# A change to a kernel

A Trainium2 kernel in Tile. Each change is traced through the code before it is run; then its result is given, and at the end why.

## The inputs

From the reference program:

~~~python
D_MODEL = 1024
BATCH = 1
SEQ = 256
DEPTH = 2
CTX_LEN = 256
GRID_W = 64
HEAD_DIM = 64
BRANCH_W = D_MODEL // 2
ATT_HEADS = BRANCH_W // HEAD_DIM
ATT_KV_HEADS = 2
ATT_GROUP = ATT_HEADS // ATT_KV_HEADS
WINDOW = 128
BLOCK = 128
ROPE_BASE = 10000.0
NEG_INF = -1e30
RWKV_HEADS = BRANCH_W // HEAD_DIM
RWKV_W = RWKV_HEADS * HEAD_DIM
W_LORA = 64
A_LORA = 64
G_LORA = 128
DECAY_SCALE = 0.606531
GN_EPS = 64e-5
S5_W = BRANCH_W
S5_GROUP_CH = 16
S5_GROUPS = S5_W // S5_GROUP_CH
S5_STATE = 64
D_FF = 2816
FFN_RES = 0.5
N_BRANCH = 3
N_MOD = 9
ALPHA = (2.0 * DEPTH) ** 0.25
BETA = (8.0 * DEPTH) ** -0.25
LN_EPS = 1e-6
ATT_Q = ATT_HEADS * HEAD_DIM
ATT_KV = ATT_KV_HEADS * HEAD_DIM
ATT_IN = ATT_Q + 2 * ATT_KV
RWKV_IN = 3 * RWKV_W + 2 * W_LORA + A_LORA + G_LORA
N_IN = ATT_IN + RWKV_IN + S5_W + N_BRANCH * D_MODEL
F32 = jnp.float32
kernel_name = 'hybrid_dit_gqa_rwkv7_s5_block'
~~~

The reference program's inputs, by name, type and shape:

~~~text
x: float32 [1, 256, 1024]
c: float32 [1, 1024]
ctx: float32 [1, 256, 1024]
c_ctx: float32 [1024]
w_ada: float32 [2, 1024, 9216]
b_ada: float32 [2, 9216]
ln_g: float32 [2, 3, 1024]
ln_b: float32 [2, 3, 1024]
ffn_w_in: float32 [2, 2, 1024, 5632]
ffn_w_out: float32 [2, 2, 2816, 1024]
w_in: float32 [2, 1024, 6208]
attn_sink: float32 [2, 8]
rwkv_mu: float32 [2, 1856]
rwkv_w0: float32 [2, 2, 512]
rwkv_w2: float32 [2, 2, 64, 512]
rwkv_a0: float32 [2, 512]
rwkv_a2: float32 [2, 64, 512]
rwkv_g2: float32 [2, 128, 512]
rwkv_k_k: float32 [2, 512]
rwkv_k_a: float32 [2, 512]
rwkv_r_k: float32 [2, 8, 64]
rwkv_gn_g: float32 [2, 512]
rwkv_gn_b: float32 [2, 512]
s5_a_re: float32 [2, 2, 32, 64]
s5_a_im: float32 [2, 2, 32, 64]
s5_log_step: float32 [2, 2, 32]
s5_b_re: float32 [2, 32, 64, 16]
s5_b_im: float32 [2, 32, 64, 16]
s5_c_re: float32 [2, 32, 16, 64]
s5_c_im: float32 [2, 32, 16, 64]
s5_d: float32 [2, 512]
s5_glu_w: float32 [2, 512, 512]
s5_glu_b: float32 [2, 512]
branch_proj: float32 [2, 3, 512, 1024]
w_out: float32 [2, 1024, 1024]
~~~

## The kernel

This version passes the check below. Parts that the changes do not touch are left out, as marked.

~~~python
import math
from contextlib import ExitStack, nullcontext
import numpy as np
import concourse.bass as bass
import concourse.tile as tile
from concourse import mybir
from concourse._compat import with_exitstack
F32 = mybir.dt.float32
F32R = mybir.dt.float32r
AF = mybir.ActivationFunctionType
ALU = mybir.AluOpType
PSUM = bass.MemoryType.PSUM
DRAM = bass.MemoryType.DRAM
D = 1024
SEQ = 256
DEPTH = 2
DFF = 2816
NF = DFF // 128
ALPHA = (2.0 * DEPTH) ** 0.25
FFN_RES = 0.5
LN_EPS = 1e-6
P = 128
HIGH = 300
WB, NWA = (3, 3, 3), 5
TAIL, NFIRST, AHEAD = 14, 5, 600
EARLY = ("AR", "BK", "bo", "v", "tm", "glo")
class Ctx:
    def __init__(self, ctx, tc):
        self.tc, self.nc = tc, tc.nc
        nc = self.nc
        self.cp = ctx.enter_context(tc.tile_pool(name="consts", bufs=1))
        self.wp = self.pool(ctx, "w")
        self.up = ctx.enter_context(tc.tile_pool(name="u", bufs=16))
        self.tp = ctx.enter_context(tc.tile_pool(name="tiny", bufs=2))
        self.dp = ctx.enter_context(tc.tile_pool(name="dram", bufs=1, space=DRAM))
        self.uid = 0
        self.mm = None
    def pool(self, es, name, bufs=1):
        return es.enter_context(self.tc.tile_pool(name=name, bufs=bufs, reuse_waits="tile"))
    def pools(self, es, name, slots, wbufs=None):
        self.sp = self.pool(es, f"s_{name}", slots)
        self.more_weights(es, name, wbufs)
    def more_weights(self, es, name, bufs):
        self.wps, self.wi = [(self.wp, WB)], 0
        if bufs:
            self.wps.append((self.pool(es, f"w_{name}"), bufs))
    def psum(self, es, name, nacc, nwide=0):
        self.ps = es.enter_context(self.tc.tile_pool(name=f"ps_{name}", bufs=3, space=PSUM, reuse_waits="tile"))
        self.nacc, self.nwide, self.ntmp = nacc, nwide, 8 - nacc - 2 * nwide
    def wide(self):
        return self.ps.tile([P, 2, 512], F32, name=self.n("pw"), tag="pw", bufs=self.nwide)
    def q(self, tag, bufs):
        return self.qp.tile([P, 512], F32, name=self.n(tag), tag=tag, bufs=bufs)
    def s(self, tag, bufs, dtype=F32):
        pool = self.ep if tag in EARLY else self.sp
        return pool.tile([P, 512], dtype, name=self.n(tag), tag=tag, bufs=bufs)
    def late(self, base, tag="late", bufs=12):
        return self.sp.tile([P, 512], F32, name=self.n(base), tag=tag, bufs=bufs)
    def load_x(self, src, after=None):
        nc, xt = self.nc, []
        for i in range(4):
            xt.append([self.late("x") for _ in range(2)])
            if src[i] is not None:
                for h in range(2):
                    nc.sync.dma_start(xt[i][h], src[i][:, h * 512:h * 512 + 512])
        return xt
    def uslot(self, dtype=F32R, base="u"):
        return self.up.tile([P, 512], dtype, name=self.n(base), tag="u")
    def n(self, base):
        self.uid += 1
        return f"{base}_{self.uid}"
    def slot(self, dtype=F32, base="s"):
        return self.sp.tile([P, 512], dtype, name=self.n(base), tag="s")
    def big(self, n, base):
        return self.sp.tile([P, n], F32, name=self.n(base), tag=base, bufs=1)
    def acc(self):
        return self.ps.tile([P, 512], F32, name=self.n("acc"), tag="acc", bufs=self.nacc)
    def tmp(self):
        return self.ps.tile([P, 512], F32, name=self.n("pt"), tag="pt", bufs=self.ntmp)
    def split_w(self, src, ahead=0):
        with self.tc.high_priority(offset=ahead) if ahead else nullcontext():
            return self.split(src, ahead and self.wi % 2)
    def split(self, src, aside):
        nc = self.nc
        pool, bufs = self.wps[self.wi % len(self.wps)]
        self.wi += 1
        raw, hi, lo = (pool.tile([P, 512], dt, name=self.n(tag), tag=tag, bufs=b)
                       for tag, dt, b in zip(("wr", "wh", "wl"), (F32, F32R, F32R), bufs))
        nc.sync.dma_start(raw.rearrange("p (k n) -> p k n", k=src.shape[1]), src)
        nc.scalar.copy(hi, raw)
        (nc.gpsimd if aside else nc.vector).tensor_tensor(lo, raw, hi.bitcast(F32), ALU.subtract)
        return hi, lo
    def columns(self, w, c, n=P, ahead=0):
        v = w.rearrange("(k p) n -> p k n", p=P)
        out, step = [], 512 // n
        for k0 in range(0, v.shape[1], step):
            hi, lo = self.split_w(v[:, k0:k0 + step, c:c + n], ahead)
            out += [(hi[:, i * n:i * n + n], lo[:, i * n:i * n + n]) for i in range(step)]
        return out
    def mm3(self, ps, wh, wl, xh, xl, first, last):
        nc = self.nc
        with self.tc.issue_after(self.mm) if first and self.mm is not None else nullcontext():
            nc.tensor.matmul(ps, wh, xh, start=first, stop=False)
        nc.tensor.matmul(ps, wh, xl, start=False, stop=False)
        i = nc.tensor.matmul(ps, wl, xh, start=False, stop=last)
        if last:
            self.mm = getattr(i, "ins", i)
    def sum(self, ps, ws, xs):
        for i, (w, x) in enumerate(zip(ws, xs)):
            self.mm3(ps, *w, *x, i == 0, i == len(ws) - 1)
    def rsqrt(self, out, var, eps):
        nc = self.nc
        shape = list(out.shape)
        t = self.tp.tile(shape, F32, name=self.n("rs"), tag="rs")
        e = self.tp.tile(shape, F32, name=self.n("re"), tag="re")
        nc.vector.tensor_scalar(t, var, eps, None, ALU.add)
        nc.gpsimd.memset(e, -0.5)
        nc.gpsimd.tensor_tensor(out, t, e, ALU.pow)
def ada(k, w_ada_l, b_ada_l, cond, groups, dst, rows_dram):
    nc = k.nc
    for chunks in groups:
        ps = k.tmp()
        n = len(chunks)
        m = 32 * n
        bt = k.sp.tile([P, 512], F32, name=k.n("mb"), tag="mb", bufs=1)
        for ci, ch in enumerate(chunks):
            nc.sync.dma_start(bt[32 * ci:32 * ci + 32, :],
                              b_ada_l[ch * 512:(ch + 1) * 512].rearrange("(o n) -> o n", o=1).broadcast_to([32, 512]))
        for kk in range(8):
            for ci, ch in enumerate(chunks):
                w = k.sp.tile([P, 512], F32, name=k.n("wa"), tag="wa", bufs=NWA)
# ... lines 132 to 136 left out
        nc.vector.tensor_tensor(rows[:m], ps[:m], bt[:m], ALU.add)
        for ci, ch in enumerate(chunks):
            nc.sync.dma_start(rows_dram[:, ch * 512:(ch + 1) * 512], rows[32 * ci:32 * ci + 2, :])
        pt = k.tmp()
        for i in range(4):
            nc.tensor.transpose(pt[:, i * P:i * P + m], rows[:m, i * P:(i + 1) * P], k.ident[:m, :m])
        for ci, ch in enumerate(chunks):
            nc.vector.tensor_copy(dst[:, :, ch * 4:ch * 4 + 4].rearrange("p s i -> p i s"),
                                  pt.rearrange("p (i c) -> p i c", i=4)[:, :, 32 * ci:32 * ci + 2])
        yield
def ln_stats(k, halves):
    nc = k.nc
    st = k.tp.tile([P, 2, 6], F32, name=k.n("bs"), tag="bs", bufs=4)
    for i, h in enumerate(halves):
        nc.vector.bn_stats(st[:, i, :], h)
    return ln_aggr(k, st)
def ln_aggr(k, st):
    nc = k.nc
    ag = k.tp.tile([P, 2], F32, name=k.n("ag"), tag="ag", bufs=4)
    nc.vector.bn_aggr(ag, st)
    r = k.tp.tile([P, 1], F32, name=k.n("rstd"), tag="rstd", bufs=4)
    k.rsqrt(r, ag[:, 1:2], LN_EPS)
    return ag, r
class Modulate:
    def __init__(self, k, mods, shift, scale):
        self.k, self.mods, self.shift = k, mods, shift
        self.u = [k.uslot() for _ in range(8)], [k.uslot() for _ in range(8)]
        self.sc1 = k.tp.tile([P, 2, 8], F32, name=k.n("sc1"), tag="sc1")
        k.nc.vector.tensor_scalar(self.sc1, mods[:, :, scale * 8:scale * 8 + 8], 1.0, None, ALU.add)
    def stream(self, s, xt):
        k, nc = self.k, self.k.nc
        nrm = []
        for t in xt:
            ag, r = ln_stats(k, t)
            nb = k.tp.tile([P, 1], F32, name=k.n("nb"), tag="nb", bufs=4)
            nc.vector.scalar_tensor_tensor(nb, ag[:, 0:1], -1.0, r, ALU.mult, ALU.mult)
            nt = [k.slot(base="nrm") for _ in range(2)]
            for h in range(2):
                nc.scalar.activation(nt[h], t[h], AF.Identity, bias=nb, scale=r)
            nrm.append(nt)
        return lambda: self.features(s, nrm)
    def features(self, s, nrm):
        k, nc = self.k, self.k.nc
        sl = slice(s * 256, s * 256 + 256)
        for f in range(8):
            pt = k.tmp()
            for j in range(2):
                nc.tensor.transpose(pt[:, j * P:(j + 1) * P], nrm[j][f // 4][:, (f % 4) * P:(f % 4 + 1) * P], k.ident)
            hi, lo = self.u[0][f][:, sl], self.u[1][f][:, sl]
            sc, sh = self.sc1[:, s, f:f + 1], self.mods[:, s, self.shift * 8 + f:self.shift * 8 + f + 1]
            v = k.sp.tile([P, 256], F32, name=k.n("v"), tag="v", bufs=2)
            nc.scalar.activation(hi, pt[:, :256], AF.Identity, bias=sh, scale=sc)
            if f % 2:
                nc.scalar.activation(v, pt[:, :256], AF.Identity, bias=sh, scale=sc)
            else:
                nc.vector.tensor_scalar(v, pt[:, :256], sc, sh, ALU.mult, ALU.add)
            nc.gpsimd.tensor_tensor(lo, v, hi.bitcast(F32), ALU.subtract)
def bcast_rows(k, src_row, base, halves=(0, 1)):
    out = []
    for h in halves:
        t = k.late(base, *(("gate", 2) if base == "gate" else ()))
        k.nc.scalar.dma_start(t, src_row[h * 512:(h + 1) * 512].rearrange("(o n) -> o n", o=1).broadcast_to([P, 512]))
        out.append(t)
    return out
class Residual:
    def __init__(self, k, xt, gates, g_row, b_row, res):
        self.k, self.xt, self.res = k, xt, res
        self.gates = {(s, h): bcast_rows(k, gates[s], "gate", (h,))[0] for h in range(2) for s in range(len(gates))}
        self.g = bcast_rows(k, g_row, "g_bc")
        self.b = bcast_rows(k, b_row, "b_bc")
        self.st = {}
    def half(self, i, h, ps):
        k, nc = self.k, self.k.nc
        t = k.slot(base="rt")
        nc.vector.scalar_tensor_tensor(t, ps, self.res, self.gates[i // 2, h], ALU.mult, ALU.mult)
        x = self.xt[i][h]
        nc.vector.scalar_tensor_tensor(x, x, ALPHA, t, ALU.mult, ALU.add)
        if i not in self.st:
            self.st[i] = k.tp.tile([P, 2, 6], F32, name=k.n("rbs"), tag="rbs", bufs=6)
        nc.vector.bn_stats(self.st[i][:, h, :], x)
    def finish(self, i):
        k, nc = self.k, self.k.nc
        ag, r = ln_aggr(k, self.st[i])
        for h in range(2):
            x = self.xt[i][h]
            nc.vector.scalar_tensor_tensor(x, x, ag[:, 0:1], self.g[h], ALU.subtract, ALU.mult)
            nc.vector.scalar_tensor_tensor(x, x, r, self.b[h], ALU.mult, ALU.add)
def first_sums(k, w, cols, u, nstream, then):
    k.more_weights(None, None, None)
    sums = [k.acc() for _ in cols]
    for c, ps in zip(cols, sums):
        k.sum(ps[:, :256], k.columns(w, c, ahead=AHEAD), [(h[:, :256], l[:, :256]) for h, l in zip(*u)])
    if then:
        with k.tc.issue_after(k.mm):
            then()
    return sums
def other_sums(k, w, cols, u, sums):
    for c, ps in zip(cols, sums):
        k.sum(ps[:, 256:], k.columns(w, c), [(h[:, 256:], l[:, 256:]) for h, l in zip(*u)])
        yield ps
FFN_COLS = [part * DFF + f * P for f in range(NF) for part in range(2)]
def ffn(k, first, side, before, mods, mrows, base, w1, w2, g_row, b_row, u, close, nstream=2):
    nc = k.nc
    ntok = 256 * nstream
    hh, hl, sums = [], [], {}
    def elementwise(f):
        g, v = (sums.pop(2 * f + part) for part in range(2))
        sg = k.slot(base="sg")
        nc.scalar.activation(sg[:, :ntok], g[:, :ntok], AF.Silu)
        nc.vector.tensor_tensor(sg[:, :ntok], sg[:, :ntok], v[:, :ntok], ALU.mult)
        h_hi, h_lo = k.slot(F32R, "hh"), k.slot(F32R, "hl")
        nc.scalar.copy(h_hi[:, :ntok], sg[:, :ntok])
        nc.gpsimd.tensor_tensor(h_lo[:, :ntok], sg[:, :ntok], h_hi.bitcast(F32)[:, :ntok], ALU.subtract)
        hh.append(h_hi)
        hl.append(h_lo)
        side(f)
    ready = other_sums(k, w1, FFN_COLS, u, first) if nstream > 1 else iter(first)
    for i, c in enumerate(FFN_COLS):
        sums[i] = next(ready) if i < len(first) else drain(gemm_T(k, u, w1, c, ntok))
        if i % 2:
            elementwise(i // 2)
    xt = before()
    gates = [mrows[s, (base + 2) * D:(base + 3) * D] for s in range(nstream)]
    r = Residual(k, xt, gates, g_row, b_row, FFN_RES)
    return down(k, r, hh, hl, w2, nstream, close)
def down(k, r, hh, hl, w, nstream, close):
    nc = k.nc
    wv = w.rearrange("(f p) n -> p f n", p=P)
    nf, nt = len(hh), 2 * nstream
    accs, count = {}, {}
    def load(h, f, ahead=0):
        return k.split_w(wv[:, f:f + 1, h * 512:h * 512 + 512], ahead)
    def products(ws, h, f, tiles):
        for i in tiles:
            n = count[i, h] = count.get((i, h), 0) + 1
            if n == 1:
                accs[i, h] = k.acc()
            tk, ps = slice(i * P, (i + 1) * P), accs[i, h]
            nc.tensor.matmul(ps, hh[f][:, tk], ws[0], start=n == 1, stop=False)
            nc.tensor.matmul(ps, hh[f][:, tk], ws[1], start=False, stop=False)
            nc.tensor.matmul(ps, hl[f][:, tk], ws[0], start=False, stop=n == nf)
        for i in tiles:
            if count[i, h] == nf:
                r.half(i, h, accs[i, h])
    todo = [(h, f) for h in range(2) for f in range(nf)]
    ntail = min(TAIL, 2 * nf) if nstream > 1 else 0
    for t in todo[:2 * nf - ntail]:
        products(load(*t), *t, range(nt))
    tail, kept = todo[2 * nf - ntail:], {}
    for s in range(nstream):
        if s:
            n = len(k.wps) * min(b[1] for _, b in k.wps)
            tail = tail[-n:] + [t for h in (1, 0) for t in tail[:-n] if t[0] == h]
            kept = {t: kept[t] for t in tail[:n]}
        for t in tail:
            if t not in kept:
                kept[t] = load(*t, AHEAD)
            products(kept[t], *t, (2 * s, 2 * s + 1))
        for i in (2 * s, 2 * s + 1):
            r.finish(i)
        then = close(s, r.xt[2 * s:2 * s + 2])
        if then and s < nstream - 1:
            then()
    return then
ATT_IN = 768
DECAY = 0.606531
GN_EPS = 64e-5
C = 64
NCH = 8
PF = dict(mu=0, w0=15, a0=23, kk=27, ka=31, rk=35, gg=39, gb=43, d=47, gl=51)
NPF = 55
def load_pf(k, l, a):
    nc = k.nc
    rows = k.tp.tile([NPF, P], F32, name=k.n("pfr"), tag="pfr", bufs=1)
    v = lambda ap: ap.rearrange("(r p) -> r p", p=P)
    mu = a["rwkv_mu"][l]
    q = [(0, 13, v(mu[0:1664])), (13, 1, v(mu[1664:1792])), (14, 1, v(mu[1728:1856])),
         (15, 8, a["rwkv_w0"][l].rearrange("d (r p) -> (d r) p", p=P)),
         (23, 4, v(a["rwkv_a0"][l])), (27, 4, v(a["rwkv_k_k"][l])), (31, 4, v(a["rwkv_k_a"][l])),
         (35, 4, a["rwkv_r_k"][l].rearrange("(r h) p -> r (h p)", h=2)),
         (39, 4, v(a["rwkv_gn_g"][l])), (43, 4, v(a["rwkv_gn_b"][l])), (47, 4, v(a["s5_d"][l])), (51, 4, v(a["s5_glu_b"][l]))]
    for r, n, ap in q:
        nc.scalar.dma_start(rows[r:r + n, :], ap)
    pt = k.tmp()
    nc.tensor.transpose(pt[:, :NPF], rows, k.ident[:NPF, :NPF])
    pf = k.tp.tile([P, NPF + 19], F32, name=k.n("pf"), tag="pf", bufs=2)
# ... lines 323 to 327 left out
def drain(g):
    while True:
        try:
            next(g)
        except StopIteration as e:
            return e.value
def gemm_T(k, u, w, c, tok=512):
    nc = k.nc
    uh, ul = u
    ws = k.columns(w, c)
    ps = k.acc()
    for kk in range(8):
        k.mm3(ps[:, :tok], *ws[kk], uh[kk][:, :tok], ul[kk][:, :tok], kk == 0, kk == 7)
        if kk % 2 and kk < 7:
            yield tok / 400
    return ps
def shift_mix(k, ps, pf, row, ns=2, tag=None):
    nc = k.nc
    zm = k.qp.tile([P, 2, 258], F32, name=k.n("zm"), tag="zm", bufs=1)
    nc.gpsimd.memset(zm[:, :, 0:1], 0.0)
    nc.gpsimd.memset(zm[:, :, 257:258], 0.0)
    p2 = ps.rearrange("p (s t) -> p s t", s=2)[:, :ns]
    nc.scalar.activation(zm[:, :ns, 1:257], p2, AF.Copy, scale=pf[:, NPF + row:NPF + row + 1])
    o = (k.s if tag[0] in ("v", "glo") else k.q)(*tag)
    o2 = o.rearrange("p (s t) -> p s t", s=2)[:, :ns]
    nc.vector.scalar_tensor_tensor(o2, p2, pf[:, row:row + 1], zm[:, :ns, 0:256], ALU.mult, ALU.add)
    nc.gpsimd.tensor_tensor(o2, o2, zm[:, :ns, 2:258], ALU.add)
    return o
class Rwkv:
    def __init__(self, k, l, a, u, w_in, pf, ctx_out):
        self.k, self.l, self.a, self.u, self.w, self.pf, self.ctx_out = k, l, a, u, w_in, pf, ctx_out
        self.ns = 1 + ctx_out
        self.tok = 256 * self.ns
        self.yd = k.dp.tile([512, 512], F32, name=k.n("rwy"), tag=f"rwy{l}")
    def common(self):
        k, nc, u, pf, tok = self.k, self.k.nc, self.u, self.pf, self.tok
        ps = yield from gemm_T(k, u, self.w, ATT_IN + 1536)
        self.wlo = shift_mix(k, ps, pf, 12, tag=("lo", 2))
        nc.scalar.activation(self.wlo, self.wlo, AF.Tanh)
        ps = yield from gemm_T(k, u, self.w, ATT_IN + 1664)
        self.alo = shift_mix(k, ps, pf, 13, tag=("lo", 2))
        ps = yield from gemm_T(k, u, self.w, ATT_IN + 1728, tok)
        self.glo = shift_mix(k, ps, pf, 14, self.ns, tag=("glo", 1))
        nc.scalar.activation(self.glo[:, :tok], self.glo[:, :tok], AF.Sigmoid)
    def col(self, name, i):
        c = PF[name] + i
        return self.pf[:, c:c + 1]
    def prep(self, p, res):
        k, nc, pf, tok, ns = self.k, self.k.nc, self.pf, self.tok, self.ns
        cs = slice(p * P, (p + 1) * P)
        lw = k.qp.tile([P, 2, P], F32, name=k.n("lw"), tag="lw", bufs=2)
# ... lines 379 to 383 left out
        zr = yield from gemm_T(k, self.u, self.w, ATT_IN + p * P, tok)
        r = shift_mix(k, zr, pf, p, ns, tag=("z", 2))
        yield
        zv = yield from gemm_T(k, self.u, self.w, ATT_IN + 1024 + p * P)
# ... lines 388 to 413 left out
        AR, BK = [], []
        pc = k.tp.tile([P, 2, NCH], F32, name=k.n("pc"), tag="pc", bufs=2)
        ch = lambda ap: ap.rearrange("p (n c) -> p n c", c=C)
        for d in range(2):
# ... lines 418 to 433 left out
            for st in range(2):
# ... lines 435 to 440 left out
                A, B = k.s("AR", 8), k.s("BK", 4)
# ... lines 442 to 451 left out
                ar[st], bk[st] = A, B
            AR.append(ar)
            BK.append(bk)
            yield
        res.update(AR=AR, BK=BK, pc=pc, v=v, bonus=bonus, p=p)
    def front(self, pr):
        k, nc = self.k, self.k.nc
        AR, BK = pr["AR"], pr["BK"]
        G = [[k.sp.tile([P, 8, 128], F32, name=k.n("G"), tag="G", bufs=8) for _ in range(2)] for _ in range(2)]
# ... lines 461 to 474 left out
        sysd = k.dp.tile([2, 16, 64, 64], F32, name=k.n("sysd"), tag="sysd", bufs=2)
# ... lines 476 to 478 left out
        A = k.sp.tile([P, 16, 16], F32, name=k.n("sysA"), tag="sysA", bufs=1)
# ... lines 480 to 483 left out
        T = k.sp.tile([P, 2, 16, 16], F32, name=k.n("sysT"), tag="sysT", bufs=1)
        prd = k.sp.tile([P, 225], F32, name=k.n("sysP"), tag="sysP", bufs=1)
# ... lines 486 to 499 left out
        X0 = k.sp.tile([P, 2, 16, C], F32, name=k.n("X0"), tag="X0", bufs=1)
# ... lines 501 to 503 left out
        for _ in range(4):
            yield 2
    def back(self, pr):
        k, nc = self.k, self.k.nc
        BK, Gv, X0 = pr["BK"], pr["G"], pr["X0"]
        BT, Z = [], []
        for st in range(2):
            for n2 in range(2):
                z = k.s("Z", 4)
                for d in range(2):
# ... lines 514 to 536 left out
                    yield 1
                Z.append(z)
            bt = []
            for h in range(2):
# ... lines 541 to 546 left out
                nc.scalar.copy(t, pb)
                bt.append(t)
                yield 1
            BT.append(bt)
        mb = lambda m: m[:, None, :].broadcast_to([P, 8, C])
        u8 = lambda ap: ap.rearrange("p (u c) -> p u c", c=C)
        X2T = [None, None]
        def mm(lhs, rhs):
            ps = k.tmp()
            for j in range(8):
                for h in range(2):
                    rows = slice(64 * h, 64 * h + 64)
                    nc.tensor.matmul(ps[rows, j * C:(j + 1) * C], lhs(j, h, rows), rhs[rows, j * C:(j + 1) * C],
                                     start=True, stop=True)
            return ps
        def double(st):
            LT = lambda j, h, rows: Gv(8 * st + j, 1 - h)[rows, 0:64]
# ... lines 564 to 586 left out
    def chain(self, pr):
        k, nc = self.k, self.k.nc
        AR, G = pr["AR"], pr["G"]
        o = pr["o"] = k.s("o", 1)
        S = None
        for st in range(2):
            out = st == 1 or self.ctx_out
            for n in range(4):
                Z = pr["Z"][2 * st + n // 2].rearrange("p (n d h c) -> p n d h c", n=2, d=2, h=2)[:, n % 2]
                BT = lambda d, h: pr["BT"][st][h][:, (2 * n + d) * C:(2 * n + d) * C + C]
                u0 = 8 * st + 2 * n
                py = k.tmp()
                for d in range(2):
                    for h in range(2):
                        rows, opp = slice(64 * h, 64 * h + 64), slice(64 - 64 * h, 128 - 64 * h)
                        o_ = py[opp, d * C:(d + 1) * C]
                        if S is not None:
                            nc.tensor.matmul(o_, AR[d][st][rows, n * 128:n * 128 + C], S[rows, d * C:(d + 1) * C],
                                             start=True, stop=False)
                        nc.tensor.matmul(o_, G(u0 + d, h)[rows, 0:64], Z[rows, d, h], start=S is None, stop=True)
                yield 1.5
                Y = k.sp.tile([P, 128], F32, name=k.n("Y"), tag="Y", bufs=2)
# ... lines 609 to 616 left out
                for h in range(2):
                    rows = slice(64 * h, 64 * h + 64)
                    src = pu[rows, :128].rearrange("p (d c) -> p d c", d=2)
                    if h:
                        nc.vector.tensor_scalar(Z[rows, :, 1 - h], src, -1.0, None, ALU.mult)
                    else:
                        nc.scalar.mul(Z[rows, :, 1 - h], src, -1.0)
                yield 1.5
                last = st == 1 and n == 3
                Sn = None
                if not last:
# ... lines 628 to 632 left out
                    Sn = k.sp.tile([P, 128], F32, name=k.n("S"), tag="S", bufs=2)
                    add = pst[:, :128]
                    if S is not None:
                        nc.vector.tensor_tensor(Sn, S, add, ALU.add)
                        add = Sn
# ... lines 638 to 659 left out
                S = Sn
                yield 1.5
    def finish(self, pr):
        k, nc, p, n = self.k, self.k.nc, pr["p"], self.tok
        o = pr["o"]
        pm = k.tmp()
        nc.tensor.matmul(pm[:, :n], k.ones_bd, o[:, :n], start=True, stop=True)
        dv = k.s("tm", 2)
        nc.vector.scalar_tensor_tensor(dv[:, :n], pm[:, :n], -1.0 / 64, o[:, :n], ALU.mult, ALU.add)
        nc.scalar.activation(o[:, :n], dv[:, :n], AF.Square)
        pv = k.tmp()
        nc.tensor.matmul(pv[:, :n], k.ones_bd, o[:, :n], start=True, stop=True)
        nc.scalar.activation(o[:, :n], pv[:, :n], AF.Sqrt, bias=k.epsgn, scale=1.0 / 64)
        nc.vector.reciprocal(o[:, :n], o[:, :n])
        nc.vector.tensor_tensor(dv[:, :n], dv[:, :n], o[:, :n], ALU.mult)
        nc.vector.tensor_scalar(dv[:, :n], dv[:, :n], self.col("gg", p), self.col("gb", p), ALU.mult, ALU.add)
        nc.gpsimd.tensor_tensor(dv[:, :n], dv[:, :n], pr["bonus"][:, :n], ALU.add)
        lg = k.sp.tile([P, P], F32, name=k.n("lg"), tag="lg", bufs=1)
        nc.sync.dma_start(lg, self.a["rwkv_g2"][self.l][:, p * P:(p + 1) * P])
        pg = k.tmp()
        nc.tensor.matmul(pg[:, :n], lg, self.glo[:, :n], start=True, stop=True)
        nc.vector.tensor_tensor(dv[:, :n], dv[:, :n], pg[:, :n], ALU.mult)
        nc.sync.dma_start(self.yd[p * P:(p + 1) * P, :n], dv[:, :n])
    def first(self):
        pr = self.pr = [{} for _ in range(4)]
        yield from self.common()
        yield from self.prep(0, pr[0])
        yield from self.front(pr[0])
        for p in range(2):
            yield from both(self.back(pr[p]), self.prep(p + 1, pr[p + 1]))
            yield from both(self.chain(pr[p]), self.front(pr[p + 1]))
            self.finish(pr[p])
            yield
        yield from both(self.back(pr[2]), self.prep(3, pr[3]))
    def last(self):
        pr = self.pr
        yield from both(self.chain(pr[2]), self.front(pr[3]))
        self.finish(pr[2])
        yield from self.back(pr[3])
        yield from self.chain(pr[3])
        self.finish(pr[3])
        yield
def both(a, b):
    for c in a:
        next(b, None)
        yield c
    yield from b
def split_slot(k, v, n=512):
    nc = k.nc
    hi, lo = k.uslot(), k.uslot()
    nc.scalar.copy(hi[:, :n], v[:, :n])
    nc.gpsimd.tensor_tensor(lo[:, :n], v[:, :n], hi.bitcast(F32)[:, :n], ALU.subtract)
    return hi, lo
def rwkv_consts():
    s = np.arange(128)[:, None] % 64
    t = np.arange(64)[None, :]
    gm = np.concatenate([(s < t), (s <= t)], 1)
    m16 = (s // 32 == t // 32) & (s // 16 % 2 == 1) & (t // 16 % 2 == 0)
    m32 = (s >= 32) & (t < 32)
    ob = (np.arange(128)[:, None] // 64 == np.arange(128)[None, :] // 64)
    anti = s + t == 63
    sm = np.broadcast_to((np.arange(512) % 64 != 0)[None, :], (128, 512))
    return [("ident", np.eye(128)), ("gmask", gm), ("m16", m16), ("m32", m32), ("ones_bd", ob), ("anti", anti), ("scanmask", sm)]
def setup_consts(k, arr, table):
    nc = k.nc
    n = arr.shape[1]
    t = k.cp.tile([P, n], F32, name="cst", tag="cst")
# ... lines 727 to 731 left out
    k.eps12 = k.cp.tile([P, 1], F32, name="eps12", tag="eps12")
    nc.vector.memset(k.eps12, 1e-12)
    k.sysr = [k.dp.tile([2, 64, 32, 64], F32, name=f"sysr{i}", tag=f"sysr{i}") for i in range(2)]
    k.epsgn = k.cp.tile([P, 1], F32, name="epsgn", tag="epsgn")
    nc.vector.memset(k.epsgn, GN_EPS)
L5 = 8
TWO_PI_A = 6.28125
TWO_PI_B = 0.0019350051879882812
TWO_PI_C = 3.019916050561733e-07
RND = 12582912.0
def cmul(nc, e, orr, oi, ar, ai, br, bi, t):
    e.tensor_tensor(orr, ar, br, ALU.mult)
    e.tensor_tensor(t, ai, bi, ALU.mult)
    e.tensor_tensor(orr, orr, t, ALU.subtract)
    e.tensor_tensor(oi, ar, bi, ALU.mult)
    e.tensor_tensor(t, ai, br, ALU.mult)
    e.tensor_tensor(oi, oi, t, ALU.add)
SIN_C = (-0.16666666663883212, 0.008333332769329755, -0.00019841086683807944, 2.75364713121978e-06, -2.4080340105632404e-08)
COS_C = (-0.49999999963991615, 0.04166665936941333, -0.0013888651845764064, 2.4774592409462825e-05, -2.6297764843283154e-07)
EXP_C = (0.5000000013514746, 0.16666666719306192, 0.04166646426204711, 0.008333298345011732, 0.0013933726919490616, 0.0001989938983899484)
def horner(V, out, z, cs):
    V.tensor_scalar(out, z, cs[-1], None, ALU.mult)
    for c in cs[-2::-1]:
        V.scalar_tensor_tensor(out, out, c, z, ALU.add, ALU.mult)
def precise_exp(k, out, x, t1, t2, t3):
    V = k.nc.vector
# ... lines 758 to 769 left out
def s5_tables(k, l, a, res):
    nc = k.nc
    tab = k.dp.tile([P, 32, 5, 128], F32, name=k.n("s5tab"), tag=f"s5tab{l}")
    slot = k.late
# ... lines 774 to 776 left out
    are, aim, mag, th, t1, t2, lr, li = (n6[:64, i] for i in range(8))
# ... lines 778 to 780 left out
    dt = k.tp.tile([64, 1], F32, name=k.n("dt"), tag="dt")
# ... lines 782 to 784 left out
    V, G = nc.vector, nc.gpsimd
    s1 = [k.tp.tile([64, 1], F32, name=k.n("dts"), tag=f"dts{i}") for i in range(3)]
# ... lines 787 to 832 left out
    lo = 1
# ... lines 834 to 844 left out
    for x, src in enumerate((pr, pi)):
# ... lines 846 to 855 left out
    for x, src in ((Br, "s5_b_re"), (Bi, "s5_b_im")):
# ... lines 857 to 860 left out
    CT = []
    for src in ("s5_c_re", "s5_c_im"):
# ... lines 863 to 872 left out
    ed = k.dp.tile([32, 16, 240], F32, name=k.n("s5ed"), tag="s5ed")
    def twice(x, g):
        lhs = k.tp.tile([P, 2, 16], F32, name=k.n("s5l"), tag="l", bufs=6)
        G.tensor_copy(lhs, v3(x)[:, g:g + 1].broadcast_to([P, 2, 16]))
        return lhs.rearrange("p x c -> p (x c)")
# ... lines 878 to 900 left out
        ws = halves(wt)
# ... lines 902 to 909 left out
    def convolution(g0, wo):
        nci = k.tp.tile([P, 2, 16], F32, name=k.n("nci"), tag="l", bufs=6)
# ... lines 912 to 926 left out
        for gi in range(2):
            nc.scalar.dma_start(ed[g0 + gi], e[32 * gi:32 * gi + 16, :240])
    def transposed(g0, ws):
        pt = k.tmp()
        for i in range(4):
            nc.tensor.transpose(pt[:, i * 128:i * 128 + 128], ws[:, i * 128:i * 128 + 128], k.ident)
        nc.scalar.copy(ws, pt)
        for x in range(2):
            nc.sync.dma_start(tab[:, g0:g0 + 2, 1 + x, :], ws[:, x * 256:x * 256 + 256].rearrange("p (g c) -> p g c", g=2))
    done = None
    for g0 in range(0, 34, 2):
# ... lines 938 to 948 left out
class S5:
    def __init__(self, k, l):
        self.k, self.l = k, l
        self.ud = k.dp.tile([8, 512, 64], F32, name=k.n("s5u"), tag="s5u", bufs=1)
        self.yd = k.dp.tile([8, 512, 64], F32, name=k.n("s5y"), tag="s5y", bufs=1)
    def put_u(self, q, ps):
        k, nc = self.k, self.k.nc
        s = k.q("st", 2)
        nc.scalar.copy(s.rearrange("p (t j) -> p t j", t=8), ps.rearrange("p (j t) -> p t j", t=8))
        nc.sync.dma_start(self.ud[:, q * 128:q * 128 + 128, :].rearrange("t p j -> p t j"), s.rearrange("p (t j) -> p t j", t=8))
    def drive(self, tab):
        k, nc = self.k, self.k.nc
        U = k.big(2048, "s5U")
# ... lines 962 to 967 left out
        for blk in range(4):
            gs = slice(blk * 8, blk * 8 + 8)
            ps = k.wide()
            for x in range(2):
                w = k.qp.tile([P, 1024], F32, name=k.n("s5w"), tag="s5w", bufs=3)
# ... lines 973 to 982 left out
    def states(self):
        k, V, x4 = self.k, self.k.nc.vector, self.x4
        l8 = k.l8[self.l]
        for i in range(1, 64):
            t = k.sp.tile([P, 2, 2, 32], F32, name=k.n("s5st"), tag="s5st", bufs=2)
# ... lines 988 to 994 left out
        for blk in range(4):
            n4 = k.sp.tile([P, 1024], F32, name=k.n("s5N"), tag="s5N", bufs=4).rearrange("p (x g j) -> p x g j", x=2, j=64)
# ... lines 997 to 1001 left out
            k.nc.gpsimd.memset(n4[b, :, :, 63:64], 0.0)
            self.n4.append(n4)
        yield
    def read(self, tab):
        k, nc = self.k, self.k.nc
        Y = self.X[:, :2048]
        for blk in range(4):
# ... lines 1009 to 1011 left out
            for gi in range(8):
                if gi == 0:
                    w = []
                    for i in (0, 3, 4):
                        w.append(k.sp.tile([P, 1024], F32, name=k.n("s5r"), tag="s5r", bufs=4))
                        nc.sync.dma_start(w[-1].rearrange("p (g c) -> p g c", g=8), tab[:, blk * 8:blk * 8 + 8, i, :])
                o = ps[:, gi * 64:gi * 64 + 64]
                ws = [t[:, gi * 128:gi * 128 + 128] for t in w]
                nc.tensor.matmul(o, ws[0], self.u3[:, blk * 8 + gi], start=True, stop=False)
                nc.tensor.matmul(o, ws[1], self.n4[blk][:, 0, gi], start=False, stop=False)
                nc.tensor.matmul(o, ws[2], self.n4[blk][:, 1, gi], start=False, stop=True)
            nc.scalar.copy(Y[:, blk * 512:blk * 512 + 512], ps)
            yield 5
# ... lines 1025 to 1029 left out
    def gelu(self, pf):
        k, nc = self.k, self.k.nc
        ge = []
        for q in range(4):
# ... lines 1034 to 1041 left out
            nc.scalar.activation(g.rearrange("p (j t) -> p t j", t=8), t3(yq), AF.Gelu_apprx_tanh)
            ge.append(g)
        return ge
    def glu(self, a, pf, ge, n):
        k, nc, l = self.k, self.k.nc, self.l
        gw = []
        for q in range(4):
            t = k.q("gw", 4)
            nc.sync.dma_start(t, a["s5_glu_w"][l][q * P:(q + 1) * P])
            gw.append(t)
        for q in range(4):
            ps = k.acc()
# ... lines 1054 to 1059 left out
NEG = -8e30
def att_consts():
    d = np.arange(128)
    R = np.zeros((128, 128), np.float32)
# ... lines 1064 to 1078 left out
class Attention:
    def __init__(self, k, l, a, zd, acst, ctx_out):
        self.k, self.l, self.a, self.zd, self.acst, self.ctx_out = k, l, a, zd, acst, ctx_out
        self.yd = k.dp.tile([512, 512], F32, name=k.n("atty"), tag=f"atty{l}")
    def load(self, i, n=512):
        t = self.k.q("attz", 4)
        self.k.nc.sync.dma_start(t[:, :n], self.zd[i * P:(i + 1) * P, :n])
        return t
    def rope(self, t):
        k, nc, cst = self.k, self.k.nc, self.cst
        q = t[:, :256]
        pr = k.wide()[:, 0, :256]
        nc.tensor.matmul(pr, cst["rot"], q, start=True, stop=True)
        s = k.q("rope", 2)
        nc.vector.tensor_tensor(s[:, :256], pr, cst["sin"], ALU.mult)
        nc.gpsimd.tensor_tensor(q, q, cst["cos"], ALU.mult)
        nc.gpsimd.tensor_tensor(q, q, s[:, :256], ALU.add)
    def run(self):
# ... lines 1097 to 1099 left out
        for c, t in ((0, ct[0]), (512, ct[1])):
            w = min(512, self.acst[0].shape[1] - c)
            nc.scalar.dma_start(t[:, :w], self.acst[0][:, c:c + w])
        off = 0
        for name, w in self.acst[1]:
            cst[name] = ct[off // 512][:, off % 512:off % 512 + w]
            off += w
        key, vz = self.load(4), self.load(5)
        sk = k.tp.tile([P, 2, 8], F32, name=k.n("sk"), tag="sk")
        nc.scalar.dma_start(sk[:, 0], a["attn_sink"][l].rearrange("(o h) -> o h", o=1).broadcast_to([P, 8]))
# ... lines 1110 to 1121 left out
        for p in range(4):
            q = self.load(p, nq * P)
            self.rope(q)
            kv = p // 2
            py = k.tmp()
            hs = slice(2 * p, 2 * p + 2)
            for qt in range(nq):
# ... lines 1129 to 1139 left out
                st = k.tp.tile([P, 4, 2], F32, name=k.n("ast"), tag="ast", bufs=4)
                nc.vector.reduce_max(st[:, 0], ps[:, :, :nk], mybir.AxisListType.X)
                nc.vector.scalar_tensor_tensor(st[:, 1], st[:, 0], -0.125, sk[:, 1, hs], ALU.mult, ALU.min)
                pt = [k.q("ap", 6) for _ in range(2)]
                for h in range(2):
# ... lines 1145 to 1163 left out
            yield
def weave(k, main, filler, ratio, drain=True, ahead=HIGH):
    due = 0.0
    while True:
        with k.tc.high_priority(offset=ahead):
            c = next(main, StopIteration)
        if c is StopIteration:
            break
        due += ratio * (1.0 if c is None else c)
        while due > 0:
            c = next(filler, StopIteration)
            if c is StopIteration:
                break
            due -= 1.0 if c is None else c
    if drain:
        for _ in filler:
            pass
class Merge:
    def __init__(self, k, l, a, gd, tok):
        self.k, self.l, self.a, self.gd, self.tok, self.m = k, l, a, gd, tok, []
    def load(self, yd):
        k = self.k
        for p in range(4):
            t = k.q("yu", 3)
            k.nc.sync.dma_start(t[:, :self.tok], yd[p * P:(p + 1) * P, :self.tok])
            yield t
    def branch(self, b, y):
        k, nc, tok = self.k, self.k.nc, self.tok
        parts = []
        for t in y:
            parts.append(split_slot(k, t, tok))
            yield
        first = not self.m
        for f in range(8):
            ws = k.columns(self.a["branch_proj"][self.l, b], f * P)
            sg = k.q("sg", 3)
            nc.scalar.dma_start(sg[:, :tok], self.gd[b * 8 + f, :, :tok])
            ps = k.acc()
            for kk in range(4):
                k.mm3(ps[:, :tok], *ws[kk], parts[kk][0][:, :tok], parts[kk][1][:, :tok], kk == 0, kk == 3)
                if kk == 1:
                    yield tok / 400
            if first:
                self.m.append(k.uslot(F32, "m"))
                nc.vector.tensor_tensor(self.m[f][:, :tok], sg[:, :tok], ps[:, :tok], ALU.mult)
            else:
                nc.vector.tensor_tensor(sg[:, :tok], sg[:, :tok], ps[:, :tok], ALU.mult)
                nc.gpsimd.tensor_tensor(self.m[f][:, :tok], self.m[f][:, :tok], sg[:, :tok], ALU.add)
            yield
MIX_COLS = [2624 + q * P for q in range(4)] + [i * P for i in (4, 5, 0, 1, 2, 3)]
def mixer(k, first, l, a, u, src, mods, mrows, acst, tab, ctx_out, spill):
    nc, tc = k.nc, k.tc
    ns = 1 + ctx_out
    tok = 256 * ns
    w_in = a["w_in"][l]
    zd = k.dp.tile([768, 512], F32, name=k.n("zatt"), tag=f"zatt{l}")
    gd = k.dp.tile([24, P, 512], F32, name=k.n("gates"), tag=f"gates{l}")
# ... lines 1221 to 1224 left out
    def columns():
        ready = other_sums(k, w_in, MIX_COLS, u, first)
        for i, c in enumerate(MIX_COLS):
            n = tok if c < 512 else 512
            ps = next(ready) if i < len(first) else drain(gemm_T(k, u, w_in, c, n))
            if i < 4:
                s5.put_u(i, ps)
                continue
            t = k.q("st", 2)
            nc.vector.tensor_copy(t[:, :n], ps[:, :n])
            nc.sync.dma_start(zd[c:c + P, :n], t[:, :n])
    def gates():
        for i in range(24):
            ps = yield from gemm_T(k, u, w_in, 3136 + i * P, tok)
            t = k.q("st", 2)
            nc.scalar.activation(t[:, :tok], ps[:, :tok], AF.Sigmoid)
            nc.sync.dma_start(gd[i, :, :tok], t[:, :tok])
            yield tok / 400
    def local():
        yield from s5.drive(tab)
        st = s5.states()
        for c in att.run():
            next(st, None)
            next(st, None)
            yield c
        yield from st
        yield from s5.read(tab)
    def project():
        yield from mg.branch(0, mg.load(att.yd))
        ge = s5.gelu(pf)
        yield
        yield from mg.branch(2, s5.glu(a, pf, ge, tok))
    gt = gates()
    with ExitStack() as es:
        k.more_weights(es, f"mix{l}", None)
        with ExitStack() as e2:
            k.sp, k.qp = k.pool(e2, f"s5{l}"), k.pool(e2, f"att{l}")
            columns()
            k.sums.close()
            k.psum(e2, f"mixa{l}", 2, 2)
            weave(k, local(), gt, W0[l], False)
        with ExitStack() as e2:
            k.psum(e2, f"mixr{l}", 2)
            k.sp, k.ep = k.pool(e2, f"rwl{l}"), k.pool(e2, f"rwe{l}")
            rw = Rwkv(k, l, a, u, w_in, pf, ctx_out)
            with ExitStack() as e3:
                k.qp = k.pool(e3, f"prep{l}")
                weave(k, rw.first(), gt, W1[l])
            with ExitStack() as e3:
                k.qp = k.pool(e3, f"proj{l}")
                weave(k, rw.last(), project(), W2[l])
    k.psum(k.sums, f"mixb{l}", 5)
    with ExitStack() as es:
        k.pools(es, f"mixb{l}", 18, (3, 3, 3))
        k.qp = k.pool(es, f"mrg{l}")
        for _ in mg.branch(1, mg.load(rw.yd)):
            pass
        parts = []
        for t in mg.m:
            hi, lo = (k.sp.tile([P, 512], F32R, name=k.n("mp"), tag="mp", bufs=16) for _ in range(2))
            nc.scalar.copy(hi[:, :tok], t[:, :tok])
            nc.gpsimd.tensor_tensor(lo[:, :tok], t[:, :tok], hi.bitcast(F32)[:, :tok], ALU.subtract)
            parts.append((hi, lo))
        gates_ = [mrows[s, 5 * D:6 * D] for s in range(ns)]
        xt = k.load_x(src)
        r = Residual(k, xt, gates_, a["ln_g"][l, 1], a["ln_b"][l, 1], 1.0)
        md = Modulate(k, mods, 6, 7)
        def close(s, x):
            spill(s, x)
            return md.stream(s, x)
        then = down(k, r, [p[0] for p in parts], [p[1] for p in parts], a["w_out"][l], ns, close)
        return md.u, first_sums(k, a["ffn_w_in"][l, 1], FFN_COLS[:NFIRST], md.u, ns, then if ns > 1 else then())
W0, W1, W2 = (0.5, 0.5), (0.3, 0.3), (1.0, 1.0)
def full(tc, cst, acst, a, out):
    nc = tc.nc
    with ExitStack() as ctx:
        k = Ctx(ctx, tc)
        k.sums = ctx.enter_context(ExitStack())
        k.psum(k.sums, "ffa0", 5)
        setup_consts(k, cst[0], cst[1])
        with tc.tile_pool(name="zero", bufs=1, reuse_waits="tile") as zp:
            z = zp.tile([P, 2048], F32, name="zero", tag="zero")
            nc.gpsimd.memset(z, 0.0)
            for t in k.sysr:
                nc.scalar.dma_start(t.rearrange("x s u t -> (x s) (u t)"), z)
        k.l8 = [k.cp.tile([P, 2, 2, 32], F32, name=f"l8_{i}", tag=f"l8_{i}") for i in range(DEPTH)]
        cond = k.cp.tile([P, 8, 32], F32, name="cond", tag="cond")
        cr = k.cp.tile([P, 8, 2], F32, name="cr", tag="cr")
        nc.gpsimd.memset(cond, 0.0)
        nc.sync.dma_start(cr[:, :, 0], a["c"][0].rearrange("(k p) -> p k", p=P))
        nc.sync.dma_start(cr[:, :, 1], a["c_ctx"].rearrange("(k p) -> p k", p=P))
        nc.scalar.activation(cond[:, :, 0:2], cr, AF.Silu)
        mods = [k.cp.tile([P, 2, 72], F32, name=f"mods{i}", tag=f"mods{i}") for i in range(DEPTH)]
        mrows = [k.dp.tile([2, 9 * D], F32, name=f"mrows{i}", tag=f"mrows{i}") for i in range(DEPTH)]
        xd = k.dp.tile([4, P, D], F32, name="xd", tag="xd")
        k.pf = [None] * DEPTH
        tabs = [None] * DEPTH
        def ada_all(l, groups):
            return ada(k, a["w_ada"][l], a["b_ada"][l], cond, groups, mods[l], mrows[l])
        def feats(l):
            k.pf[l] = load_pf(k, l, a)
        A_, B_, C_, D_, E_ = [0, 1, 2, 3], [4, 5, 6, 7], [8, 9, 10, 11], [12, 13, 14, 15], [16, 17]
        FB = ((2, 2, 2), (3, 3, 3))
        xin = [a["x"][0, 0:P], a["x"][0, P:2 * P], a["ctx"][0, 0:P], a["ctx"][0, P:2 * P]]
        xdram = [xd[i] for i in range(4)]
        def spill(s, x):
            for i in range(2):
                for h in range(2):
                    nc.sync.dma_start(xd[2 * s + i][:, h * 512:h * 512 + 512], x[i][h])
        u = None
        for l in range(DEPTH):
            ctx_out = l < DEPTH - 1
            with ExitStack() as es:
                k.pools(es, f"ffa{l}", 46, FB[l] if l else None)
                if l == 0:
                    xt = k.load_x(xin)
                    for _ in ada_all(0, [A_]):
                        pass
                    md = Modulate(k, mods[l], 0, 1)
                    then = [md.stream(s, xt[2 * s:2 * s + 2]) for s in range(2)]
                    then[0]()
                    u = md.u
                    first = first_sums(k, a["ffn_w_in"][l, 0], FFN_COLS[:NFIRST], u, 2, then[1])
                    k.more_weights(es, "ffa0", FB[l])
                feats(l)
                res = {}
                tg = s5_tables(k, l, a, res)
                ag = ada_all(0, [B_, C_, D_, E_]) if l == 0 else iter(())
                def side(f):
                    next(tg, None)
                    next(ag, None)
                    next(ag, None)
                def before(l=l):
                    for _ in ag:
                        pass
                    for _ in tg:
                        pass
                    tabs[l] = res["tab"]
                    with tc.issue_after(getattr(res["last"], "ins", res["last"])):
                        return k.load_x(xdram if l else xin)
                def close(s, x, l=l):
                    if s == 0:
                        close.md = Modulate(k, mods[l], 3, 4)
                    if s == 0 or l < DEPTH - 1:
                        spill(s, x)
                    return close.md.stream(s, x)
                then = ffn(k, first, side, before, mods[l], mrows[l], 0, a["ffn_w_in"][l, 0], a["ffn_w_out"][l, 0], a["ln_g"][l, 0], a["ln_b"][l, 0], u, close)
                u = close.md.u
                first = first_sums(k, a["w_in"][l], MIX_COLS[:NFIRST], u, 2, then)
            src = [xdram[i] if i < 2 or ctx_out else None for i in range(4)]
            u, first = mixer(k, first, l, a, u, src, mods[l], mrows[l], acst, tabs[l], ctx_out, spill)
            with ExitStack() as es:
                k.pools(es, f"ffb{l}", 46, FB[l])
                ag = ada_all(1, [A_, B_, C_, D_, E_]) if l == 0 else iter(())
                def side(f):
                    next(ag, None)
                    next(ag, None)
                def before(l=l):
                    for _ in ag:
                        pass
                    return k.load_x(src)
                def close(s, x, l=l):
                    if l < DEPTH - 1:
                        if s == 0:
                            close.md = Modulate(k, mods[l + 1], 0, 1)
                        spill(s, x)
                        return close.md.stream(s, x)
                    else:
                        for i in range(2):
                            for h in range(2):
                                nc.sync.dma_start(out[i * P:(i + 1) * P, h * 512:h * 512 + 512], x[i][h])
                then = ffn(k, first, side, before, mods[l], mrows[l], 6, a["ffn_w_in"][l, 1], a["ffn_w_out"][l, 1], a["ln_g"][l, 2], a["ln_b"][l, 2], u, close, 1 + ctx_out)
                if ctx_out:
                    u = close.md.u
                    first = first_sums(k, a["ffn_w_in"][l + 1, 0], FFN_COLS[:NFIRST], u, 2, then)
_INS = ['x', 'c', 'ctx', 'c_ctx', 'w_ada', 'b_ada', 'ln_g', 'ln_b', 'ffn_w_in', 'ffn_w_out', 'w_in', 'attn_sink',
        'rwkv_mu', 'rwkv_w0', 'rwkv_w2', 'rwkv_a0', 'rwkv_a2', 'rwkv_g2', 'rwkv_k_k', 'rwkv_k_a', 'rwkv_r_k',
        'rwkv_gn_g', 'rwkv_gn_b', 's5_a_re', 's5_a_im', 's5_log_step', 's5_b_re', 's5_b_im', 's5_c_re', 's5_c_im',
        's5_d', 's5_glu_w', 's5_glu_b', 'branch_proj', 'w_out']
def kernel(**inputs):
    import concourse.bacc as _bacc
    import concourse.tile as _tile
    from concourse.bass_utils import run_bass_kernel_spmd as _run
    nc = _bacc.Bacc("TRN2", target_bir_lowering=False, num_devices=1)
    arrays, args = {}, {}
    def put(name, arr):
        arr = np.ascontiguousarray(arr)
        arrays[f"in_{name}_dram"] = arr
        return nc.dram_tensor(f"in_{name}_dram", arr.shape, mybir.dt.from_np(arr.dtype), kind="ExternalInput").ap()
    for name in _INS:
        args[name] = put(name, inputs[name])
    tables = []
    for name, parts in (("cst", rwkv_consts()), ("acst", att_consts())):
        arr = np.concatenate([np.asarray(p, np.float32) for _, p in parts], 1)
        tables.append((put(name, arr), [(n, p.shape[1]) for n, p in parts]))
    out = nc.dram_tensor("out_0_dram", (1, SEQ, D), F32, kind="ExternalOutput").ap()
    with _tile.TileContext(nc) as tc:
# ... lines 1422 to 1425 left out
~~~

## The check

Each version is built for the chip and then run in the instruction-level simulator with its race detector on. The run must end, and the outputs must be finite and agree with the reference within bounds. A version can fail by a data race, a semaphore race, a deadlock, NaN or inf, wrong values, a read of memory that it has not written, or a refusal by the build. The simulator fills memory that was never written with NaN and refuses most reads of bytes that still belong to an earlier tile. Tile gives a tile its slot at its first write; tiles of one tag take their slots in the order in which the code first writes them, while other ready work may be reordered; a deadlock over slots is found when the kernel is built.

## Change 1, to the kernel above

~~~diff
--- before.py
+++ after.py
@@ -22,7 +22,7 @@
 P = 128
 HIGH = 300
 WB, NWA = (3, 3, 3), 5
-TAIL, NFIRST, AHEAD = 14, 5, 600
+HELD, NFIRST, AHEAD = 8, 5, 600
 EARLY = ("AR", "BK", "bo", "v", "tm", "glo")
 class Ctx:
     def __init__(self, ctx, tc):
@@ -77,14 +77,14 @@
         return self.ps.tile([P, 512], F32, name=self.n("acc"), tag="acc", bufs=self.nacc)
     def tmp(self):
         return self.ps.tile([P, 512], F32, name=self.n("pt"), tag="pt", bufs=self.ntmp)
-    def split_w(self, src, ahead=0):
+    def split_w(self, src, ahead=0, held=False):
         with self.tc.high_priority(offset=ahead) if ahead else nullcontext():
-            return self.split(src, ahead and self.wi % 2)
-    def split(self, src, aside):
+            return self.split(src, ahead and self.wi % 2, held)
+    def split(self, src, aside, held):
         nc = self.nc
         pool, bufs = self.wps[self.wi % len(self.wps)]
         self.wi += 1
-        raw, hi, lo = (pool.tile([P, 512], dt, name=self.n(tag), tag=tag, bufs=b)
+        raw, hi, lo = (self.slot(dt, tag) if held and tag != "wr" else pool.tile([P, 512], dt, name=self.n(tag), tag=tag, bufs=b)
                        for tag, dt, b in zip(("wr", "wh", "wl"), (F32, F32R, F32R), bufs))
         nc.sync.dma_start(raw.rearrange("p (k n) -> p k n", k=src.shape[1]), src)
         nc.scalar.copy(hi, raw)
@@ -258,14 +258,12 @@
     xt = before()
     gates = [mrows[s, (base + 2) * D:(base + 3) * D] for s in range(nstream)]
     r = Residual(k, xt, gates, g_row, b_row, FFN_RES)
-    return down(k, r, hh, hl, w2, nstream, close)
-def down(k, r, hh, hl, w, nstream, close):
+    return down(k, r, hh, hl, w2, nstream, close, HELD)
+def down(k, r, hh, hl, w, nstream, close, nheld):
     nc = k.nc
     wv = w.rearrange("(f p) n -> p f n", p=P)
     nf, nt = len(hh), 2 * nstream
     accs, count = {}, {}
-    def load(h, f, ahead=0):
-        return k.split_w(wv[:, f:f + 1, h * 512:h * 512 + 512], ahead)
     def products(ws, h, f, tiles):
         for i in tiles:
             n = count[i, h] = count.get((i, h), 0) + 1
@@ -278,25 +276,25 @@
         for i in tiles:
             if count[i, h] == nf:
                 r.half(i, h, accs[i, h])
+    nkept = len(k.wps) * min(b[1] for _, b in k.wps)
     todo = [(h, f) for h in range(2) for f in range(nf)]
-    ntail = min(TAIL, 2 * nf) if nstream > 1 else 0
-    for t in todo[:2 * nf - ntail]:
-        products(load(*t), *t, range(nt))
-    tail, kept = todo[2 * nf - ntail:], {}
-    for s in range(nstream):
-        if s:
-            n = len(k.wps) * min(b[1] for _, b in k.wps)
-            tail = tail[-n:] + [t for h in (1, 0) for t in tail[:-n] if t[0] == h]
-            kept = {t: kept[t] for t in tail[:n]}
+    ntail = min(nkept + nheld, 2 * nf)
+    tail = []
+    for j, (h, f) in enumerate(todo):
+        left = len(todo) - j
+        ws = k.split_w(wv[:, f:f + 1, h * 512:h * 512 + 512], 0 if left > ntail else AHEAD, nkept < left <= ntail)
+        if left > ntail:
+            products(ws, h, f, range(nt))
+        else:
+            tail.append((ws, h, f))
+    for i in range(nt):
         for t in tail:
-            if t not in kept:
-                kept[t] = load(*t, AHEAD)
-            products(kept[t], *t, (2 * s, 2 * s + 1))
-        for i in (2 * s, 2 * s + 1):
-            r.finish(i)
-        then = close(s, r.xt[2 * s:2 * s + 2])
-        if then and s < nstream - 1:
-            then()
+            products(*t, (i,))
+        r.finish(i)
+        if i % 2:
+            then = close(i // 2, r.xt[i - 1:i + 1])
+            if then and i < nt - 1:
+                then()
     return then
 ATT_IN = 768
 DECAY = 0.606531
@@ -1275,7 +1273,7 @@
                 weave(k, rw.last(), project(), W2[l])
     k.psum(k.sums, f"mixb{l}", 5)
     with ExitStack() as es:
-        k.pools(es, f"mixb{l}", 18, (3, 3, 3))
+        k.pools(es, f"mixb{l}", 22, (3, 3, 3))
         k.qp = k.pool(es, f"mrg{l}")
         for _ in mg.branch(1, mg.load(rw.yd)):
             pass
@@ -1292,7 +1290,7 @@
         def close(s, x):
             spill(s, x)
             return md.stream(s, x)
-        then = down(k, r, [p[0] for p in parts], [p[1] for p in parts], a["w_out"][l], ns, close)
+        then = down(k, r, [p[0] for p in parts], [p[1] for p in parts], a["w_out"][l], ns, close, 2)
         return md.u, first_sums(k, a["ffn_w_in"][l, 1], FFN_COLS[:NFIRST], md.u, ns, then if ns > 1 else then())
 W0, W1, W2 = (0.5, 0.5), (0.3, 0.3), (1.0, 1.0)
 def full(tc, cst, acst, a, out):
~~~

### Trace

**Step 1. The hunks in order.**
- Constants: `TAIL` goes, `HELD = 8` comes.
- `split_w` / `split`: new argument `held`; with it, `hi` and `lo` come from `self.slot(dt, tag)` (pool `sp`, tag "s", 2 KiB each), while `raw` stays on "wr".
- `ffn`: passes `HELD` to `down`.
- `down` signature: `nheld`; the inner `load` goes.
- `down` body: `nkept`, `ntail`; the tail loads once into a list and is multiplied one token tile at a time, instead of one stream at a time with reloads.
- `mixer`: "s" grows from 18 to 22 slots, and `down(..., 2)`.

**Step 2. Names and signatures.**
`split` has one printed caller, `split_w`, which passes all three arguments. `columns` calls `split_w(..., ahead)`, so `held` is False there. Both printed callers of `down` pass the eighth argument. `self.slot(dt, tag)` matches `slot(self, dtype=F32, base="s")`. `TAIL` has no printed reader left. Nothing is undefined.

**Step 3. Operands.**
`hi` is F32R [P, 512], written by `nc.scalar.copy`; `lo` is written by vector or gpsimd from SBUF. GpSimd may not touch PSUM, as the Trainium skill's PSUM page states, and neither input is there. Tag "s" already mixes F32 and F32R through `hh`/`hl`, of the same byte size. Legal.

**Step 4. Loop numbers.**
- ffa0 and ffb0: `FB[0]=(2,2,2)` and `WB=(3,3,3)`, so nkept = 2·2 = 4 and ntail = 12. nf = 22 and todo has 44 entries. j = 0..31 is main (all of h=0, then h=1 with f 0..9); left 12..5 is held (f 10..17); left 4..1 is kept (f 18..21).
- ffa1 and ffb1: nkept = 6 and ntail = 14. Main ends at h=1 f 7; held is f 8..15; kept is f 16..21.
- mixb: nf = 8, nkept = 6, ntail = 8. Main is all of h=0; tail is all of h=1, 2 held and 6 kept.

The kept loads alternate over two pools through `self.wi += 1`, so each pool gives 2 (or 3) "wh" and "wl" slots, which all fit at once. A held load advances `wi` but takes only "wr" there, released by its own copy and subtract. Every tail weight can therefore be live together.

**Step 5. Are the sums complete?**
For each tile i and h=1, main gives 10 (or 8, or 0) products and the tail gives the rest: 22 = 10+12 = 8+14, and 8 = 0+8. `count == nf` is met at the last, which sets `stop` and calls `r.half`. h=0 always ends in main, so `r.finish(i)` follows both halves of `st[i]`. `close(i // 2, r.xt[i - 1:i + 1])` gives tiles (0,1) at i=1 and (2,3) at i=3. With nt=2, i=1 closes and does not call `then`; the mixer runs `then()` itself. In ffb1 `close` returns None, which the `then and` test accepts. Values agree.

**Step 6. PSUM.**
Tag "acc" has 5 banks. Four h=0 sums finish through `r.half`, freeing banks for the four h=1 sums. In ffn all four h=1 banks are first written in main. In mixb each h=1 bank is first written at its own i. Each sum has its own bank, so `start=n == 1` clears nobody else's bits; the PSUM page's warning about two groups opened in one bank does not apply. Interleaving with transposes into "pt" banks is harmless.

**Step 7. Slots of "s" in ffa0 and ffb0.**
46 slots: 44 hold `hh`/`hl`, 2 are over. Four `rt` of h=0 pass through those 2 and precede the held tiles in code. Can 8 held weights, 16 slots, be found? The tail no longer uses f 0..9, so main's end releases 20 slots, leaving 22. After 16, 6 remain: 1 or 2 for `rt`, 4 for `nrm`. No shortage.

The held writes run with `AHEAD` priority. Could they take the 2 spare slots before `rt` and stop the h=0 sums? Slots of one tag go in the order of first writes in the code, and `r.half(i, 0)` is written at j = 21, earlier. Closed.

**Step 8. Slots in ffa1, the tight one.**
Main ends at f 7, releasing 16; with 2 spare, 18. Held takes 16, leaving exactly 2, with 28 slots on `hh`/`hl` f 8..21.
- i=0 and i=1: one `rt` each, released by the `x` update.
- `close(0)`: `stream` wants 4 `nrm`. The first two fill the pool; the third finds none.
- `features(0)` transposes need `nrm[0]` and `nrm[1]`, so they cannot release the first two.

Is this a cycle? The third `nrm` waits for a release of f 8..21 or of a held weight, whose last reader is the product for i=3. Those products need `hh`, `hl`, the loaded weights and `accs[2,1]`, `accs[3,1]`, both already owned since main. None reads an `rt`, an `nrm` or a transpose result, and `down` puts no `issue_after` on them. They are ready work and may pass the unready transposes on TensorE. After them the slots come free, the third and fourth `nrm` are written, then `rt` of i=2, in code order. Not a cycle, only a delay.

The last `close(1)` finds everything released. ffb1 has no `nrm` at all, since its `close` only stores.

**Step 9. Other tags.**
"gate" has 2 slots for 4 tiles in order h0s0, h0s1, h1s0, h1s1. All h=0 halves lie in main and precede any h=1 half, so the second pair gets its slots. "late" is 8 `x` + 2 + 2 = 12, unchanged. "rbs" with 6 slots holds 4. "wr" waits run forward: a held raw waits at most on main's products, which need earlier raws only. `first_sums` takes "w" slots after the tail's kept weights, released by i=3.

**Step 10. mixb slots and space.**
4 held + `rt` + 8 `nrm` is at most about 14 of 22. Space, printed tags in KiB: u 32, w 18, s 44, mp 32, late 24, gate 4, v 2, w_mixb 18, yu and sg 12 = 186. ffa0, which already builds: u 32, w 18, s 92, late 24, gate 4, v 2, mb 2, wa 10, w_ffa0 12 = 196, beside the same constants. mixb stays below it.

**Step 11. Races and order.**
The removed reloads take their own DMAs, copies and subtracts along, and their semaphores, which Tile made. Held slots reuse `hh` slots after release on all readers. `setup_consts`, `s5_tables` and the lines in `mixer` are partly left out and touch none of this in print.

**Step 12. Weighing.**
The riskiest access is the `nrm` write of ffa1, with 2 slots left. It is closed by `accs[i, h] = k.acc()` having run for all four tiles in main, so the i=2 and i=3 products can run and release slots. No fault was found; the forecast is a pass, with the residual risk being a slot deadlock at that place.

Verdict before the run: it passes the check (chance of passing: 77 in 100).

### Result

The version passed the check.

## Why change 1 passed

A near version deadlocked:

~~~text
DeadlockException: Deadlock detected!
Tile re_2692_12771 (needed by I-12773, InstMemset from kernel.py::117) is waiting for a slot of tag 're' of pool 'tiny' (bufs=2); all of that tag's slots are held by re_2679_12694, re_2687_12752.
Tile gate_2597_12466 (needed by I-12467, InstDMACopy from kernel.py::198) is waiting for a slot of tag 'gate' of pool 's_mixb0' (bufs=2); all of that tag's slots are held by gate_2595_12462, gate_2596_12464.
Tile wr_2854_13476 (needed by I-13479, InstDMACopy from kernel.py::89) is waiting for a slot of tag 'wr' of pool 'w_ffb0' (bufs=2); all of that tag's slots are held by wr_2831_13373, wr_2837_13409.
[cut]
~~~

From that version to this one:

~~~diff
--- before.py
+++ after.py
@@ -1274,5 +1274,5 @@
     k.psum(k.sums, f"mixb{l}", 5)
     with ExitStack() as es:
-        k.pools(es, f"mixb{l}", 27, (3, 3, 3))
+        k.pools(es, f"mixb{l}", 22, (3, 3, 3))
         k.qp = k.pool(es, f"mrg{l}")
         for _ in mg.branch(1, mg.load(rw.yd)):
@@ -1291,5 +1291,5 @@
             spill(s, x)
             return md.stream(s, x)
-        then = down(k, r, [p[0] for p in parts], [p[1] for p in parts], a["w_out"][l], ns, close, 6)
+        then = down(k, r, [p[0] for p in parts], [p[1] for p in parts], a["w_out"][l], ns, close, 2)
         return md.u, first_sums(k, a["ffn_w_in"][l, 1], FFN_COLS[:NFIRST], md.u, ns, then if ns > 1 else then())
 W0, W1, W2 = (0.5, 0.5), (0.3, 0.3), (1.0, 1.0)
~~~

The fragile place is the `gate` tag in `mixer`. `Residual` makes gates in the order (h0,s0), (h0,s1), (h1,s0), (h1,s1), and `bcast_rows` gives them 2 slots. Both h=0 gates must therefore be read out before the h=1 pair can come in.

`ntail = min(nkept + nheld, 2 * nf)` decides this. In mixb0, nf = 8 and nkept = 2·3 = 6. With `close, 2)` the tail is 8, exactly h=1, so main runs `r.half(i, 0)` for all four tiles before any h=1 half.

The near version passed 6, so the tail was 12: h=0 f 4..7 and all of h=1. The tail loop `for i in range(nt)` then finishes both halves of tile 0 before tile 1. `r.half(0, 1)` needs gate (h1,s0), while (h0,s0) is still needed by `r.half(1, 0)` and (h0,s1) by tiles 2 and 3. The message shows this: gate_2597 waits, held by gate_2595 and gate_2596 in `s_mixb0`.

The link that closes the cycle is likely the "s" tag. `rt` of (0,1) is first written before `rt` of (1,0), so the latter cannot pass and free its gate. The 're' and 'wr' waits are likely consequences. The rule is Tile's first-write order within a tag. In `ffn` the tails are 12 and 14 against nf = 22, so h=0 stays in main.

On a chip. No chip run of this version is shown, and a pass in the simulator leaves that open.

The trace in hindsight. The forecast was right. Step 9 decided it: "all h=0 halves lie in main and precede any h=1 half", resting on step 4's mixb split of 8 main and 8 tail loads. The recounts agree: tails 12, 14 and 8; 18 slots less 16 held in ffa1; 186 and 196 KiB. Step 12 named the ffa1 `nrm` slots as riskiest; the pass settles that they do not deadlock at build. The trace did not say that mixb has no margin: one held weight more would move an h=0 load into the tail. A tail of 9 was not run; 12 was. Step 11 leaned on left-out lines, and said so.

To carry over. When a loop over halves is reordered so that one token tile finishes both halves before the next, check that buffers with slots for only one half are fully read before the second half's first use; here that means a tail of at most `nf` loads.
